# A change to a kernel

A Trainium2 kernel in Tile. Each change is traced through the code before it is run; then its result is given, and at the end why.

## The inputs

From the reference program:

~~~python
D_MODEL = 1024
BATCH = 1
SEQ = 256
DEPTH = 1
GRID_W = 64
CTX_LEN = 256
HGRN_HEADS = 4
HGRN_DK = 128
HGRN_DV = 128
HGRN_W = HGRN_HEADS * HGRN_DK
GLA_HEADS = 4
GLA_DK = 64
GLA_DV = 128
GLA_WK = GLA_HEADS * GLA_DK
GLA_WV = GLA_HEADS * GLA_DV
GLA_GATE_RANK = 16
GLA_GATE_NORMALIZER = 16.0
CHUNK = 64
IN_SIZES = (HGRN_W, HGRN_W, HGRN_W, HGRN_W, HGRN_W,
            GLA_WK, GLA_WK, GLA_WV, GLA_GATE_RANK, GLA_GATE_RANK, GLA_WV,
            D_MODEL, D_MODEL)
IN_DIM = sum(IN_SIZES)
N_EXPERTS = 32
TOP_K = 4
D_EXPERT = 1024
SWIGLU_LIMIT = 7.0
SWIGLU_ALPHA = 1.702
MOE_BLOCK = 256
NORM_EPS = 1e-6
kernel_name = "hybrid_hgrn2_gla_moe_prefix_dit"
_drawn_inputs = setup_inputs
def setup_inputs(seed: int = 0) -> dict:
    key = jax.random.key(seed)
    ks = jax.random.split(key, 27)
    nrm = lambda k, shape, s: jax.random.normal(k, shape, jnp.float32) * s
    gain = lambda k, shape: 1.0 + 0.02 * jax.random.normal(k, shape, jnp.float32)
    D, E, F = D_MODEL, N_EXPERTS, D_EXPERT
    return {
        "x": nrm(ks[0], (BATCH, SEQ, D), 1.0),
        "c": nrm(ks[1], (BATCH, D), 1.0),
        "ctx": nrm(ks[2], (BATCH, CTX_LEN, D), 1.0),
        "c_ctx": nrm(ks[3], (D,), 1.0),
        "w_ada": nrm(ks[4], (DEPTH, D, 6 * D), 0.5 * D ** -0.5),
        "b_ada": nrm(ks[5], (DEPTH, 6 * D), 0.01),
        "g_pre_mix": gain(ks[6], (DEPTH, D)),
        "g_post_mix": gain(ks[7], (DEPTH, D)),
        "g_pre_ffn": gain(ks[8], (DEPTH, D)),
        "g_post_ffn": gain(ks[9], (DEPTH, D)),
        "w_in": nrm(ks[10], (DEPTH, D, IN_DIM), D ** -0.5),
        "hgrn_lb": nrm(ks[11], (DEPTH + 1, 2, HGRN_W), 0.1),
        "hgrn_norm_w": gain(ks[12], (DEPTH, HGRN_DV)),
        "gla_gk_w2": nrm(ks[13], (DEPTH, 2, GLA_GATE_RANK, GLA_WK), GLA_GATE_RANK ** -0.5),
        "gla_gk_b": nrm(ks[14], (DEPTH, 2, GLA_WK), 0.1),
        "gla_norm_w": gain(ks[15], (DEPTH, GLA_DV)),
        "w_up_a": nrm(ks[16], (DEPTH, HGRN_W, D), HGRN_W ** -0.5),
        "w_up_b": nrm(ks[17], (DEPTH, GLA_WV, D), GLA_WV ** -0.5),
        "w_o": nrm(ks[18], (DEPTH, D, D), D ** -0.5),
        "w_router": nrm(ks[19], (DEPTH, D, E), D ** -0.5),
        "b_router": nrm(ks[20], (DEPTH, E), 0.01),
        "w_gate": nrm(ks[21], (DEPTH, E, D, F), D ** -0.5),
        "b_gate": nrm(ks[22], (DEPTH, E, F), 0.01),
        "w_up": nrm(ks[23], (DEPTH, E, D, F), D ** -0.5),
        "b_up": nrm(ks[24], (DEPTH, E, F), 0.01),
        "w_down": nrm(ks[25], (DEPTH, E, F, D), F ** -0.5),
        "b_down": nrm(ks[26], (DEPTH, E, D), 0.01),
    }
def setup_inputs(seed=0):
    import zlib
    import numpy as np
    out = dict(_drawn_inputs(seed))
    spreads = {}
    factors = {'g_post_mix': 4.354,
     'g_post_ffn': 8.0,
     'hgrn_norm_w': 7.767,
     'gla_norm_w': 4.674,
     'b_router': 2.9,
     'b_gate': 8.0,
     'b_up': 8.0,
     'b_down': 8.0}
    for name, (base, spread) in spreads.items():
        noise = np.random.default_rng([zlib.crc32(name.encode()), seed]).standard_normal(out[name].shape)
        drawn = base * np.exp(spread * noise) if base else spread * noise
        out[name] = __import__('jax').numpy.asarray(drawn.astype(out[name].dtype))
    for name, factor in factors.items():
        out[name] = (out[name] * factor).astype(out[name].dtype)
    return out
~~~

## The kernel

This version passes the check below. Parts that the changes do not touch are left out, as marked.

~~~python
from contextlib import ExitStack
import concourse.bass as bass
import concourse.tile as tile
from concourse import mybir
from concourse.masks import make_identity
from concourse._compat import with_exitstack
F32 = mybir.dt.float32
F32R = mybir.dt.float32r
I32 = mybir.dt.int32
U32 = mybir.dt.uint32
AF = mybir.ActivationFunctionType
ALU = mybir.AluOpType
AX = mybir.AxisListType
ENG = mybir.EngineType
PSUM = bass.MemoryType.PSUM
P = 128
D = 1024
KT = D // P
L = 256
T = 512
NB = T // P
EPS = 1e-6
NE = 32
SLOTS = 64
NG = 2
UNIT = 2048
RING_A = 3
RING_B = 7
RING_C = 6
C_QA, C_ZF, C_ZB, C_IA, C_OGA, C_QB, C_VB, C_R, C_OGB, C_MGA, C_MGB = (
# ... lines 31 to 40 left out
):
    nc = tc.nc
    dbg = dbg or (lambda name, ap: None)
    def bcast_row(ap, n):
        return bass.AP(tensor=ap.tensor, offset=ap.offset, ap=[[0, P], [1, n]])
    def mm(o, a, b, start, stop):
        nc.tensor.matmul(o, lhsT=a, rhs=b, start=start, stop=stop, skip_group_check=True)
    def mm3(o, a, b, start, stop):
        mm(o, a[0], b[0], start, False)
        mm(o, a[0], b[1], False, False)
        mm(o, a[1], b[0], False, stop)
    def tr(o, i, n=P):
        nc.tensor.transpose(o, i, ident[:n, :n])
    const = ctx.enter_context(tc.tile_pool(name="const", bufs=1, side="left"))
    rings = [ctx.enter_context(tc.tile_pool(name="ring_a", bufs=RING_A, side="left"))]
    slots = [0] * RING_A
    scan_ctx = ExitStack()
    scan = scan_ctx.enter_context(tc.tile_pool(name="scan", bufs=1, side="left"))
    mix_ctx = ExitStack()
    mix = mix_ctx.enter_context(tc.tile_pool(name="mix", bufs=1, side="right"))
    ps_ctx = ExitStack()
    pb = ps_ctx.enter_context(tc.tile_pool(name="pb", bufs=3, space=PSUM))
    px = ps_ctx.enter_context(tc.tile_pool(name="px", bufs=2, space=PSUM))
    psc = ps_ctx.enter_context(tc.tile_pool(name="psc", bufs=1, space=PSUM))
    po = ps_ctx.enter_context(tc.tile_pool(name="po", bufs=2, space=PSUM))
    stream = []
    loaded = {}
    at = {"load": 0, "take": 0, "done": 0, "turn": 0}
    def cols(key, w, c0, n=256):
        stream.append((key, w[:, c0:c0 + n].rearrange("(kt p) n -> p kt n", p=P)))
    def rows_(key, w, k0, n):
        stream.append((key, w[k0 * P:(k0 + n) * P, :].rearrange("(kt p) n -> p kt n", p=P)))
    def load_more():
        while at["load"] < min(at["done"] + len(slots), len(stream)):
            key, src = stream[at["load"]]
            pool = rings[slots[at["turn"] % len(slots)]]
            at["turn"] += 1
            t = pool.tile([P, UNIT], F32, name="wt")
            v = t.rearrange("p (k n) -> p k n", k=src.shape[1])
            nc.sync.dma_start(v, src)
            loaded[key] = v
            at["load"] += 1
    def grow(name, n):
        rings.append(ctx.enter_context(tc.tile_pool(name=name, bufs=n, side="left")))
        slots[:] = [len(rings) - 1] * n + slots[at["turn"] % len(slots):] + slots[:at["turn"] % len(slots)]
        at["turn"] = 0
    def take(key, hold=False):
        assert stream[at["take"]][0] == key, (stream[at["take"]][0], key)
        if not hold:
            at["done"] = at["take"]
        load_more()
        at["take"] += 1
        return loaded.pop(key)
    def both(name, w, c0):
        for h in range(2):
            cols(f"{name}{h}", w, c0 + 256 * h)
# ... lines 97 to 125 left out
        for nm, w in (("g", w_gate), ("u", w_up), ("d", w_down)):
            for k in range(4):
                rows_(f"{nm}{e}{k}", w[0, e], 2 * k, 2)
    rows = scan.tile([100, P], F32, name="rows")
# ... lines 130 to 134 left out
    x_sb = mix.tile([P, 2, D], F32, name="v_a")
    ctx_sb = mix.tile([P, 2, D], F32, name="v_b")
# ... lines 137 to 141 left out
    ident = const.tile([P, P], F32, name="ident")
    make_identity(nc, ident)
    ones = const.tile([P, P], F32, name="ones")
    nc.vector.memset(ones, 1.0)
    half = const.tile([P, 8], F32, name="half")
    nc.vector.memset(half, -0.5)
    mask_f = scan.tile([P, P], F32, name="mask_f")
    mask_b = scan.tile([P, P], F32, name="mask_b")
# ... lines 150 to 153 left out
    sel2 = const.tile([P, 2], F32, name="sel2")
# ... lines 155 to 157 left out
    rmask = scan.tile([P, T], F32, name="rmask")
    nc.vector.memset(rmask, 1.0)
    nc.vector.memset(rmask.rearrange("p (b t) -> p b t", t=P)[:, :, 0:1], 0.0)
    hmask = scan.tile([P, 2], F32, name="hmask")
    nc.vector.tensor_reduce(hmask, ident.rearrange("p (h j) -> p h j", h=2), axis=AX.X, op=ALU.add)
    pm = [scan.tile([P, 4, P], F32, name=f"pm{d}") for d in range(2)]
    for d in range(2):
        nc.gpsimd.memset(pm[d], 0.0)
    def rsqrt_mean(dst, ss, n):
        nc.vector.tensor_scalar(dst, ss, 1.0 / n, EPS, op0=ALU.mult, op1=ALU.add)
        nc.gpsimd.tensor_tensor(dst, dst, half[:, :dst.shape[1]], op=ALU.pow)
    par_ps = px.tile([P, 4, P], F32, name="px")
    tr(par_ps[:, 0, 0:100], rows, 100)
    par = const.tile([P, 100], F32, name="par")
# ... lines 172 to 174 left out
    cst = const.tile([P, KT, 32], F32, name="cst")
    nc.gpsimd.memset(cst, 0.0)
    csig = const.tile([P, 16], F32, name="csig")
# ... lines 178 to 181 left out
    xn_t = [scan.tile([P, KT // 2, T], F32, name=nm) for nm in ("lf", "cum")]
    for i in range(4):
        src = (x_sb if i < 2 else ctx_sb)[:, i % 2]
        xn = mix.tile([P, D], F32, name="xn", bufs=2)
        ss = const.tile([P, 1], F32, name="ss", bufs=4)
        nc.scalar.activation(xn, src, AF.Square, accum_out=ss)
        rs = const.tile([P, 1], F32, name="rs", bufs=4)
        rsqrt_mean(rs, ss, D)
        nc.vector.tensor_scalar(xn, src, rs, None, op0=ALU.mult)
        for g in range(2):
            pt = px.tile([P, 4, P], F32, name="px")
# ... lines 193 to 199 left out
    mod = const.tile([P, 48, 2], F32, name="mod")
    def ada_rows(j):
        ps = pb.tile([P, 512], F32, name="pb")
        for h in range(2):
            w = take(f"ada{j}{h}")
            for k in range(KT):
                g = 32 * (k % 4)
                mm(ps[g:g + 32, h * 256:(h + 1) * 256], cst[:, k, :], w[:, k, :], k < 4, k >= 4)
        ar = mix.tile([P, 512], F32, name="ar", bufs=2)
        nc.scalar.copy(ar, ps)
        return ar
    def ada_cols(j):
        ar = ada_rows(j)
        pc = px.tile([P, 4, P], F32, name="px")
        for cc in range(4):
            mm(pc[:, cc, 0:2], ar[:, cc * P:(cc + 1) * P], sel2, True, True)
        nc.vector.tensor_tensor(mod[:, 4 * j:4 * j + 4, :], pc[:, :, 0:2],
                                bada_t[:, 4 * j:4 * j + 4].unsqueeze(2).to_broadcast([P, 4, 2]), op=ALU.add)
    def ada_bcast(j, dst, gain):
        ar = ada_rows(j)
        pg = pb.tile([P, 512], F32, name="pb")
        mm(pg, sel2[:, 0:1].to_broadcast([P, P]), ar, True, True)
        s = slice(512 * (j % 2), 512 * (j % 2) + 512)
        br = mix.tile([P, 512], F32, name="ar", bufs=2)
        nc.scalar.dma_start(br, bcast_row(b_ada[0, 512 * j:512 * (j + 1)], 512))
        gr = mix.tile([P, D], F32, name="xn", bufs=2)[:, :512]
        nc.scalar.dma_start(gr, bcast_row(gain[0, s], 512))
        nc.vector.tensor_add(br, pg, br)
        nc.gpsimd.tensor_mul(dst[:, s], br, gr)
    for j in range(4):
        ada_cols(j)
    a1 = const.tile([P, KT, 2], F32, name="a1")
    nc.vector.scalar_tensor_tensor(a1, mod[:, 8:16, :], 1.0, gpre_t.unsqueeze(2).to_broadcast([P, KT, 2]),
                                   op0=ALU.add, op1=ALU.mult)
    h_hi = [mix.tile([P, KT, L], F32R, name=f"h_hi{s}") for s in range(2)]
    h_lo = [mix.tile([P, KT, L], F32R, name=f"h_lo{s}") for s in range(2)]
# ... lines 236 to 243 left out
    lmax = const.tile([P, 8], F32, name="lmax")
    nc.vector.tensor_max(lmax, lbv[:, 0], lbv[:, 1])
    lexp = const.tile([P, 2, 8], F32, name="lexp")
    nc.vector.tensor_sub(lexp, lbv, lmax.unsqueeze(1).to_broadcast([P, 2, 8]))
    nc.scalar.activation(lexp, lexp, AF.Exp)
    lsum = const.tile([P, 8], F32, name="lsum")
    nc.vector.tensor_add(lsum, lexp[:, 0], lexp[:, 1])
    nc.vector.reciprocal(lsum, lsum)
    lb = const.tile([P, 8], F32, name="lb")
    oml = const.tile([P, 8], F32, name="oml")
    nc.vector.tensor_mul(lb, lexp[:, 0], lsum)
    nc.vector.tensor_scalar(oml, lb, -1.0, 1.0, op0=ALU.mult, op1=ALU.add)
    def split(src):
        kk, n = src.shape[1:]
        pairs = []
        for k0 in range(0, kk, kk // 2):
            hi, lo = (mix.tile([P, kk // 2, n], F32R, name=nm, bufs=3) for nm in ("whi", "wlo"))
            s = src[:, k0:k0 + kk // 2]
            nc.scalar.copy(hi, s)
            nc.vector.tensor_sub(lo, s, hi.bitcast(F32))
            pairs += [(hi[:, k], lo[:, k]) for k in range(kk // 2)]
        return pairs
    def proj_t(key, both_streams, evac):
        w = split(take(key))
        n = 2 if both_streams else 1
        for m in range(2):
            ps = pb.tile([P, 512], F32, name="pb")
            c_ = slice(m * P, (m + 1) * P)
            for s in range(n):
                for k in range(KT):
                    mm3(ps[:, s * L:(s + 1) * L], (w[k][0][:, c_], w[k][1][:, c_]), (h_hi[s][:, k], h_lo[s][:, k]),
                        k == 0, k == KT - 1)
            evac(m, ps[:, :n * L])
    def proj_m(key, ntok, evac):
        w = split(take(key))
        for t in range(ntok):
            ps = pb.tile([P, 512], F32, name="pb")
            o = ps[:, :256]
            s = slice((t % 2) * P, (t % 2 + 1) * P)
            for k in range(KT):
                mm3(o, (h_hi[t // 2][:, k, s], h_lo[t // 2][:, k, s]), w[k], k == 0, k == KT - 1)
            evac(t, o)
    def decays(d, lf, n, kt, kk, q_t, esc, kscale):
        cum = scan.tile([P, 4, T], F32, name="cum")
# ... lines 288 to 296 left out
        tot = scan.tile([P, 4, NB], F32, name="tot")[:, :n]
        ref = scan.tile([P, 4, NB], F32, name="ref")[:, :n]
        wx = scan.tile([P, 3, n], F32, name="wx")
# ... lines 300 to 307 left out
        else:
            nc.vector.tensor_add(tot, cb[:, :, :, P - 1], lfb[:, :, :, P - 1])
            nc.vector.tensor_copy(ref[:, :, 0:2], cb[:, :, 0:2, P // 2])
            nc.vector.memset(ref[:, :, 2], 0.0)
            nc.vector.tensor_scalar(ref[:, :, 3], tot[:, :, 2], -1.0, None, op0=ALU.mult)
            nc.vector.tensor_sub(wx[:, 0], tot[:, :, 1], ref[:, :, 1])
            nc.vector.tensor_sub(wx[:, 2], tot[:, :, 0], ref[:, :, 0])
            nc.vector.tensor_add(wx[:, 1], wx[:, 2], tot[:, :, 1])
            nc.vector.tensor_add(wx[:, 2], wx[:, 2], ref[:, :, 1])
        rb = ref.unsqueeze(3).to_broadcast([P, n, NB, P])
        for g in range(n):
            if d == 0:
                nc.vector.tensor_tensor(cb[:, g], rb[:, g], cb[:, g], op=ALU.subtract)
            else:
                nc.vector.tensor_tensor(cb[:, g], cb[:, g], rb[:, g], op=ALU.subtract)
        qt = scan.tile([P, n, L], F32, name=f"qt{n}{d}")
        nc.scalar.activation(lf[:, :n], cum[:, :n], AF.Exp, scale=esc)
        nc.scalar.activation(qt, cum[:, :n, 0:L], AF.Exp, scale=-esc)
        ws = scan.tile([P, 3, 4], F32, name=f"ws{n}{d}")
        if n == 4:
            nc.scalar.activation(ws, wx, AF.Exp, scale=esc)
        else:
            nc.scalar.activation(wx, wx, AF.Exp, scale=esc)
            for hh in range(2):
                nc.vector.tensor_scalar(ws[:, :, hh::2], wx, hmask[:, hh:hh + 1], None, op0=ALU.mult)
        for g in range(n):
            if kscale is None:
                nc.vector.tensor_mul(kt[:, g], kk[:, g], lf[:, g])
            else:
                nc.vector.scalar_tensor_tensor(kt[:, g], kk[:, g], kscale[:, g:g + 1], lf[:, g],
                                               op0=ALU.mult, op1=ALU.mult)
        nc.vector.tensor_mul(qt, qt, q_t)
        return kt, qt, ws
    q_a = scan.tile([P, 4, L], F32, name="q_a")
    for h in range(2):
        proj_t(f"qa{h}", False, lambda m, o: nc.scalar.copy(q_a[:, 2 * h + m], o))
    br_a = []
    for d in range(2):
        sp = scan.tile([P, 4, T], F32, name=f"sp{d}")
        lf = scan.tile([P, 4, T], F32, name="lf")
        def evac_z(m, o):
            nc.scalar.activation(sp[:, 2 * h + m], o, AF.Sigmoid, scale=-1.0)
            nc.scalar.activation(lf[:, 2 * h + m], o, AF.Sigmoid)
        for h in range(2):
            proj_t(f"z{'fb'[d]}{h}", True, evac_z)
        for g in range(4):
            i = 4 * d + g
            nc.scalar.activation(lf[:, g], lf[:, g], AF.Ln, scale=oml[:, i:i + 1], bias=lb[:, i:i + 1])
        br_a.append(decays(d, lf, 4, sp, sp, q_a, 1.0, oml[:, 4 * d:4 * d + 4]))
    v_a = mix.tile([P, NB, 512], F32, name="v_a")
    for h in range(2):
        proj_m(f"ia{h}", NB, lambda t, o: nc.scalar.copy(v_a[:, t, h * 256:(h + 1) * 256], o))
    def states(br, n, v):
        gw = 4 // n
        res = []
        for d in range(2):
            kt, _, ws = br[d]
            first, second = (0, 1) if d == 0 else (1, 0)
            def keys_t(b):
                pt = px.tile([P, 4, P], F32, name="px")
                for g in range(n):
                    tr(pt[:, g], kt[:, g, b * P:(b + 1) * P])
                ks = scan.tile([P, 4, P], F32, name="ks", bufs=2)
                nc.scalar.copy(ks[:, :n], pt[:, :n])
                return ks
            def outer(blocks):
                kss = [keys_t(b) for b in blocks]
                p_ = px.tile([P, 4, P], F32, name="px")
                for g in range(n):
                    for i, b in enumerate(blocks):
                        mm(p_[:, g * gw:(g + 1) * gw, :], kss[i][:, g],
                           v[:, b, g * gw * P:(g + 1) * gw * P], i == 0, i == len(blocks) - 1)
                return p_
            def wb(i):
                return ws[:, i].unsqueeze(2).to_broadcast([P, 4, P])
            sc_ = outer((2, 3))
            s1 = scan.tile([P, 4, P], F32, name=f"s1{d}")
            s2 = scan.tile([P, 4, P], F32, name=f"s2{d}")
            nc.vector.tensor_tensor(s1, sc_, wb(0), op=ALU.mult)
            nc.vector.tensor_tensor(s2, sc_, wb(1), op=ALU.mult)
            xl = outer((first,))
            t_ = scan.tile([P, 4, P], F32, name="ks", bufs=2)
            nc.vector.tensor_tensor(t_, xl, wb(2), op=ALU.mult)
            nc.gpsimd.tensor_tensor(s2, s2, t_, op=ALU.add)
            res.append({first: s1, second: s2})
        return res
    def outputs(br, n, v, st, b, q_rhs):
        gw = 4 // n
        o = po.tile([P, 4, P], F32, name="po")
        ts_ = slice(b * P, (b + 1) * P)
        for d in range(2):
            kt, qt, _ = br[d]
            sc_ = psc.tile([P, 4, P], F32, name="psc")
            for g in range(n):
                mm(sc_[:, g * gw:(g + 1) * gw, :], kt[:, g, ts_], q_rhs(d, g, ts_), True, True)
            nc.vector.copy_predicated(
                pm[d], (mask_f, mask_b)[d].bitcast(I32).unsqueeze(1).to_broadcast([P, 4, P]), sc_)
            for g in range(n):
                mm(o[:, g * gw:(g + 1) * gw, :], qt[:, g, ts_], st[d][b][:, g * gw:(g + 1) * gw, :],
                   d == 0 and g == 0, False)
            for h in range(4):
                mm(o[:, h], pm[d][:, h], v[:, b, h * P:(h + 1) * P], False, d == 1 and h == 3)
        return o
    def gates(nm, nw):
        g_ = mix.tile([P, 2, 512], F32, name="og")
        nwb = scan.tile([P, P], F32, name="nw", bufs=2)
        nc.scalar.dma_start(nwb, bcast_row(nw[0], P))
        for h in range(2):
            def evac(t, o):
                s = g_[:, t, h * 256:(h + 1) * 256]
                nc.scalar.activation(s, o, AF.Sigmoid)
                nc.vector.tensor_mul(s, s, o)
                s = s.rearrange("p (h v) -> p h v", v=P)
                nc.gpsimd.tensor_tensor(s, s, nwb.unsqueeze(1).to_broadcast([P, 2, P]), op=ALU.mult)
            proj_m(f"{nm}{h}", 2, evac)
        return g_
    def readout(hl, o, b, gate):
        sq = scan.tile([P, 4, P], F32, name="ks", bufs=2)
        nc.scalar.activation(sq, o, AF.Square)
        ss = scan.tile([P, 4], F32, name="ss4", bufs=2)
        nc.vector.tensor_reduce(ss, sq, axis=AX.X, op=ALU.add)
        rs = scan.tile([P, 4], F32, name="rs4", bufs=2)
        rsqrt_mean(rs, ss, P)
        y = scan.tile([P, 4, P], F32, name="ks", bufs=2)
        nc.vector.tensor_tensor(y, o, rs.unsqueeze(2).to_broadcast([P, 4, P]), op=ALU.mult)
        nc.vector.tensor_tensor(y, y, gate[:, b].rearrange("p (h v) -> p h v", v=P), op=ALU.mult)
        pt = px.tile([P, 4, P], F32, name="px")
        for h in range(4):
            tr(pt[:, h], y[:, h])
        sl = slice(b * P, (b + 1) * P)
        nc.scalar.copy(hl[:, 0, :, sl], pt)
        nc.vector.tensor_sub(hl[:, 1, :, sl], pt, hl[:, 0, :, sl].bitcast(F32))
    st_a = states(br_a, 4, v_a)
    ada_cols(6)
    q_b = scan.tile([P, 2, L], F32, name="q_b")
    k_b = scan.tile([P, 2, T], F32, name="k_b")
    proj_t("qkb0", False, lambda m, o: nc.scalar.activation(q_b[:, m], o, AF.Copy, scale=0.125))
    proj_t("qkb1", True, lambda m, o: nc.scalar.copy(k_b[:, m], o))
    w_r = mix.tile([P, D], F32, name="xn", bufs=2).rearrange("p (k n) -> p k n", k=KT)
    nc.scalar.dma_start(w_r, w_in[0, :, C_R:C_R + P].rearrange("(kt p) n -> p kt n", p=P))
    w2 = mix.tile([32, 512], F32, name="ar", bufs=2).rearrange("p (d n) -> p d n", d=2)
# ... lines 449 to 452 left out
    ps = pb.tile([P, 512], F32, name="pb")
    for s in range(2):
        for k in range(KT):
            mm3(ps[:, s * L:(s + 1) * L], w[k], (h_hi[s][:, k], h_lo[s][:, k]),
                k == 0, k == KT - 1)
    r_t = scan.tile([32, T], F32, name="r_t")
    nc.scalar.copy(r_t, ps[0:32, :])
    ada_cols(7)
    br_b = []
    for d in range(2):
        al = scan.tile([P, 4, T], F32, name="lf")
        ab = scan.tile([P, 4, T], F32, name="cum")
        for g in range(2):
            ps = pb.tile([P, 512], F32, name="pb")
            mm(ps, w2[:, d, g * P:(g + 1) * P], r_t, True, True)
            nc.vector.tensor_scalar(al[:, g], ps, gkb_t[:, 2 * d + g:2 * d + g + 1], None, op0=ALU.add)
        nc.scalar.activation(ab[:, :2], al[:, :2], AF.Abs)
        nc.scalar.activation(ab[:, :2], ab[:, :2], AF.Exp, scale=-1.0)
        nc.scalar.activation(ab[:, :2], ab[:, :2], AF.Ln, bias=1.0)
        nc.vector.scalar_tensor_tensor(al[:, :2], al[:, :2], 0.0, ab[:, :2], op0=ALU.min, op1=ALU.subtract)
        kt2 = scan.tile([P, 2, T], F32, name=f"kt2{d}")
        br_b.append(decays(d, al, 2, kt2, k_b, q_b, 1.0 / 16.0, None))
    v_b = mix.tile([P, NB, 512], F32, name="v_b")
    for h in range(2):
        proj_m(f"vb{h}", NB, lambda t, o: nc.scalar.copy(v_b[:, t, h * 256:(h + 1) * 256], o))
    qbd = []
    for d in range(2):
        z = scan.tile([P, 2, 2, L], F32, name=("q_a", "qbd1")[d])
        nc.gpsimd.memset(z, 0.0)
        for hh in range(2):
            pr_ = slice(64 * hh, 64 * hh + 64)
            nc.gpsimd.tensor_copy(z[pr_, :, hh, :], br_b[d][1][pr_])
        qbd.append(z)
    ada_cols(8)
    og = gates("oga", hgrn_norm_w)
    y_a = mix.tile([P, 2, 4, L], F32R, name="h_hi1")
    for b in range(2):
        o = outputs(br_a, 4, v_a, st_a, b, lambda d, g, t: br_a[d][1][:, g, t])
        readout(y_a, o, b, og)
    ada_cols(9)
    st_b = states(br_b, 2, v_b)
    og = gates("ogb", gla_norm_w)
    y_b = mix.tile([P, 2, 4, L], F32R, name="h_lo1")
    for b in range(2):
        o = outputs(br_b, 2, v_b, st_b, b, lambda d, g, t: qbd[d][:, g, :, t])
        readout(y_b, o, b, og)
    scan_ctx.close()
    late = ctx.enter_context(tc.tile_pool(name="late", bufs=1, side="left"))
    grow("ring_b", RING_B)
    def merge_gate(dst, nm):
        n = int(nm[-1])
        for h in range(2):
            c0 = n * 512 + h * 256
            proj_m(f"{nm}{h}", 2, lambda t, o: nc.scalar.activation(dst[:, t, c0:c0 + 256], o, AF.Sigmoid))
    mga = mix.tile([P, 2, D], F32, name="v_a")
    mgb = mix.tile([P, 2, D], F32, name="v_b")
    gt1 = late.tile([P, D], F32, name="gt1")
    gt2 = late.tile([P, D], F32, name="gt2")
    x1 = late.tile([P, 2, D], F32, name="x1")
# ... lines 512 to 520 left out
    for i, (mg, y) in enumerate(((mga, y_a), (mgb, y_b))):
        for n in range(2):
            w = split(take(f"up{'ab'[i]}{n}"))
            for t in range(2):
                ps = pb.tile([P, 512], F32, name="pb")
                s = slice(t * P, (t + 1) * P)
                for k in range(4):
                    mm3(ps, (y[:, 0, k, s], y[:, 1, k, s]), w[k], k == 0, k == 3)
                s = slice(n * 512, (n + 1) * 512)
                nc.vector.tensor_mul(mg[:, t, s], mg[:, t, s], ps)
                if i:
                    nc.gpsimd.tensor_tensor(mga[:, t, s], mga[:, t, s], mg[:, t, s], op=ALU.add)
        if i == 0:
            ada_bcast(11, gt2, g_post_ffn)
    m_hi = mix.tile([P, KT, L], F32R, name="h_hi0")
    m_lo = mix.tile([P, KT, L], F32R, name="h_lo0")
    for t in range(2):
        for g in range(2):
            pt = px.tile([P, 4, P], F32, name="px")
            for k in range(4):
                tr(pt[:, k], mga[:, t, (4 * g + k) * P:(4 * g + k + 1) * P])
            sl = (slice(None), slice(4 * g, 4 * g + 4), slice(t * P, (t + 1) * P))
            nc.scalar.copy(m_hi[sl], pt)
            nc.vector.tensor_sub(m_lo[sl], pt, m_hi[sl].bitcast(F32))
    mo = mix.tile([P, 2, D], F32, name="v_b")
    mss = late.tile([P, 2, 4], F32, name="mss")
    for n in range(4):
        w = split(take(f"wo{n}"))
        for t in range(2):
            ps = pb.tile([P, 512], F32, name="pb")
            o = ps[:, :256]
            s = slice(t * P, (t + 1) * P)
            for k in range(KT):
                mm3(o, (m_hi[:, k, s], m_lo[:, k, s]), w[k], k == 0, k == KT - 1)
            sq = mix.tile([P, 512], F32, name="ar", bufs=2)
            nc.scalar.activation(sq[:, :256], o, AF.Square, accum_out=mss[:, t, n:n + 1])
            nc.vector.tensor_mul(mo[:, t, n * 256:(n + 1) * 256], o, gt1[:, n * 256:(n + 1) * 256])
    xn2 = late.tile([P, 2, D], F32, name="xn2")
    for t in range(2):
        ss = const.tile([P, 1], F32, name="ss", bufs=4)
        nc.vector.tensor_reduce(ss, mss[:, t], axis=AX.X, op=ALU.add)
        rs = const.tile([P, 1], F32, name="rs", bufs=4)
        rsqrt_mean(rs, ss, D)
        nc.vector.scalar_tensor_tensor(x1[:, t], mo[:, t], rs, x1[:, t], op0=ALU.mult, op1=ALU.add)
        ss2 = const.tile([P, 1], F32, name="ss", bufs=4)
        nc.scalar.activation(xn2[:, t], x1[:, t], AF.Square, accum_out=ss2)
        rs2 = const.tile([P, 1], F32, name="rs", bufs=4)
        rsqrt_mean(rs2, ss2, D)
        nc.vector.tensor_scalar(xn2[:, t], x1[:, t], rs2, None, op0=ALU.mult)
    dbg("x1", x1)
    before = mix.tile([P, P], F32, name="before")
    nc.gpsimd.affine_select(out=before, in_=ones, pattern=[[1, P]], compare_op=ALU.is_ge, fill=0.0,
                            base=-1, channel_multiplier=-1)
    a2 = late.tile([P, KT], F32, name="a2")
    nc.vector.scalar_tensor_tensor(a2, mod[:, 32:40, 0], 1.0, gffn_t, op0=ALU.add, op1=ALU.mult)
    sh2 = mod[:, 24:32, 0]
    wr = late.tile([P, KT, NE], F32, name="wr")
    nc.scalar.dma_start(wr, w_router[0].rearrange("(kt p) e -> p kt e", p=P))
    brt = mix.tile([P, NE], F32, name="brt")
    nc.scalar.dma_start(brt, bcast_row(b_router[0], NE))
    bias_t = []
    for nm, bsrc in (("bg", b_gate), ("bu", b_up)):
        bt = late.tile([P, 256], F32, name=nm)
        brow = mix.tile([P, 2, P], F32, name="ar", bufs=2)
        nc.scalar.dma_start(brow, bsrc[0].rearrange("e (r n) -> (e r) n", n=P).rearrange("(a p) n -> p a n", p=P))
        pt = px.tile([P, 4, P], F32, name="px")
        for a in range(2):
            tr(pt[:, a], brow[:, a])
        nc.vector.tensor_copy(bt, pt[:, 0:2].rearrange("p a n -> p (a n)"))
        bias_t.append(bt.rearrange("p (e h c) -> p e c h", h=2, c=4))
    h2_t = mix.tile([P, KT, L], F32, name="h_hi0")
    for t in range(2):
        for g in range(2):
            pt = px.tile([P, 4, P], F32, name="px")
            for k in range(4):
                kk = 4 * g + k
                tr(pt[:, k], xn2[:, t, kk * P:(kk + 1) * P])
            for k in range(4):
                kk = 4 * g + k
                if g:
                    nc.scalar.activation(h2_t[:, kk, t * P:(t + 1) * P], pt[:, k], AF.Identity,
                                         scale=a2[:, kk:kk + 1], bias=sh2[:, kk:kk + 1])
                else:
                    nc.vector.tensor_scalar(h2_t[:, kk, t * P:(t + 1) * P], pt[:, k], a2[:, kk:kk + 1],
                                            sh2[:, kk:kk + 1], op0=ALU.mult, op1=ALU.add)
    lg = mix.tile([P, 2, NE], F32, name="lg")
    for t in range(2):
        pl = psc.tile([P, 4, P], F32, name="psc")
        for k in range(KT):
            mm(pl[:, 0, :NE], h2_t[:, k, t * P:(t + 1) * P], wr[:, k], k == 0, k == KT - 1)
        nc.vector.tensor_add(lg[:, t], pl[:, 0, :NE], brt)
    dbg("lg", lg)
    iota_e = mix.tile([P, NE], F32, name="iota_e")
    nc.gpsimd.iota(iota_e, pattern=[[1, NE]], base=0, channel_multiplier=0,
                   allow_small_or_imprecise_dtypes=True)
    top = mix.tile([P, 2, 8], F32, name="top")
    idx = mix.tile([P, 2, 8], U32, name="idx")
    for t in range(2):
        nc.vector.max(top[:, t], lg[:, t])
        nc.vector.max_index(idx[:, t], top[:, t], lg[:, t])
    idf = mix.tile([P, 2, 4], F32, name="idf")
    nc.vector.tensor_copy(idf, idx[:, :, 0:4])
    pr = mix.tile([P, 2, 4], F32, name="pr")
    psum_ = mix.tile([P, 2], F32, name="psum_")
    nc.vector.tensor_tensor(pr, top[:, :, 0:4], top[:, :, 0:1].to_broadcast([P, 2, 4]), op=ALU.subtract)
    nc.scalar.activation(pr, pr, AF.Exp)
    nc.vector.tensor_reduce(psum_, pr, axis=AX.X, op=ALU.add)
    nc.vector.reciprocal(psum_, psum_)
    nc.vector.tensor_tensor(pr, pr, psum_.unsqueeze(2).to_broadcast([P, 2, 4]), op=ALU.mult)
    hit = mix.tile([P, 8, NE], F32, name="hit")
    nc.vector.tensor_tensor(hit, iota_e.unsqueeze(1).to_broadcast([P, 8, NE]),
                            idf.rearrange("p t k -> p (t k)").unsqueeze(2).to_broadcast([P, 8, NE]),
                            op=ALU.is_equal)
    sel = mix.tile([P, 2, NE], F32, name="sel")
    nc.vector.tensor_reduce(sel, hit.rearrange("p (t k) e -> p t e k", k=4), axis=AX.X, op=ALU.add)
    nc.vector.tensor_tensor(hit, hit, pr.rearrange("p t k -> p (t k)").unsqueeze(2).to_broadcast([P, 8, NE]),
                            op=ALU.mult)
    wgt = late.tile([P, 2, NE], F32, name="wgt")
    nc.vector.tensor_reduce(wgt, hit.rearrange("p (t k) e -> p t e k", k=4), axis=AX.X, op=ALU.add)
    pp = psc.tile([P, 4, P], F32, name="psc")
    mm(pp[:, 0, :NE], before, sel[:, 0], True, True)
    mm(pp[:, 1, :NE], ones, sel[:, 0], True, False)
    mm(pp[:, 1, :NE], before, sel[:, 1], False, True)
    mm(pp[:, 2, :NE], ones, sel[:, 0], True, False)
    mm(pp[:, 2, :NE], ones, sel[:, 1], False, True)
    pos = late.tile([P, 2, NE], F32, name="pos")
    nc.vector.scalar_tensor_tensor(pos, pp[:, 0:2, :NE], 1000.0, sel, op0=ALU.add, op1=ALU.mult)
    nc.vector.tensor_scalar(pos, pos, -1000.0, None, op0=ALU.add)
    more = late.tile([1, NE], I32, name="more")
    more_f = late.tile([1, 2, NE], F32, name="more_f")
    for i in range(2):
        nc.vector.tensor_scalar(more_f[:, i], pp[0:1, 2, :NE], float(SLOTS * (i + 1)), None, op0=ALU.is_gt)
    nc.vector.tensor_add(more, more_f[:, 0], more_f[:, 1])
    dbg("wgt", wgt)
# ... lines 655 to 658 left out
    moe = ctx.enter_context(tc.tile_pool(name="moe", bufs=1, side="right"))
    grow("ring_c", RING_C)
    qg = ctx.enter_context(tc.tile_pool(name="qg", bufs=1, space=PSUM))
    qt_ = ctx.enter_context(tc.tile_pool(name="qt_", bufs=2, space=PSUM))
    qx = ctx.enter_context(tc.tile_pool(name="qx", bufs=1, space=PSUM))
    qc = ctx.enter_context(tc.tile_pool(name="qc", bufs=2, space=PSUM))
    iota_s = late.tile([P, SLOTS], F32, name="iota_s")
    nc.gpsimd.iota(iota_s, pattern=[[1, SLOTS]], base=0, channel_multiplier=0,
                   allow_small_or_imprecise_dtypes=True)
    acc = moe.tile([P, 2, D], F32, name="acc")
    def gather(e0, n, off, tag):
        s = moe.tile([P, 2, n, SLOTS], F32, name="oh" + tag, bufs=2)
        for t in range(2):
            src = pos[:, t, e0:e0 + n]
            if off:
                sh = moe.tile([P, n], F32, name="shp" + tag, bufs=2)
                nc.vector.tensor_scalar(sh, src, float(-off), None, op0=ALU.add)
                src = sh
            nc.vector.tensor_tensor(s[:, t], iota_s.unsqueeze(1).to_broadcast([P, n, SLOTS]),
                                    src.unsqueeze(2).to_broadcast([P, n, SLOTS]), op=ALU.is_equal)
        xt = moe.tile([P, KT, n, SLOTS], F32, name="xt" + tag, bufs=1 if tag else 2)
        w_ = n * SLOTS
        per = 512 // (NG * SLOTS)
        for k2 in range(KT // per):
            pg = qx.tile([P, per, NG * SLOTS], F32, name="qx")
            for j in range(per):
                k = per * k2 + j
                for t in range(2):
                    mm(pg[:, j, :w_], xn2[:, t, k * P:(k + 1) * P],
                       s[:, t].rearrange("p e s -> p (e s)"), t == 0, t == 1)
            for j in range(per):
                k = per * k2 + j
                nc.scalar.activation(xt[:, k].rearrange("p e s -> p (e s)"), pg[:, j, :w_],
                                     AF.Identity, scale=a2[:, k:k + 1], bias=sh2[:, k:k + 1])
        return s, xt
    def expert(e, s, xt, wts):
        pw = moe.tile([P, 2, 2, SLOTS], F32, name="pw", bufs=2)
        for t in range(2):
            nc.vector.tensor_scalar(pw[:, t], s[:, t].unsqueeze(1).to_broadcast([P, 2, SLOTS]),
                                    wgt[:, t, e:e + 1], None, op0=ALU.mult)
        gu = []
        for i, nm in enumerate(("g", "u")):
            ps = qg.tile([P, 512], F32, name="q" + nm)
            for k in range(KT):
                w = wts(f"{nm}{e}{k // 2}")
                for h in range(2):
                    mm(ps[64 * h:64 * h + 64, :], xt[:, k], w[:, k % 2, h * 512:(h + 1) * 512],
                       k == 0, k == KT - 1)
            sb = moe.tile([P, 512], F32, name="gus", bufs=2)
            nc.scalar.copy(sb, ps)
            pt = qt_.tile([P, 4, 2, SLOTS], F32, name="qt_")
            for cc in range(4):
                tr(pt[:, cc].rearrange("p h s -> p (h s)"), sb[:, cc * P:(cc + 1) * P])
            r = moe.tile([P, 4, 2, SLOTS], F32, name="r" + nm, bufs=2)
            nc.vector.tensor_tensor(r, pt, bias_t[i][:, e].unsqueeze(3).to_broadcast([P, 4, 2, SLOTS]),
                                    op=ALU.add)
            gu.append(r)
        g, u = (a.rearrange("p c h s -> p (c h s)") for a in gu)
        nc.vector.tensor_scalar(g, g, 7.0, None, op0=ALU.min)
        nc.vector.tensor_scalar(u, u, 7.0, -7.0, op0=ALU.min, op1=ALU.max)
        sg = moe.tile([P, 512], F32, name="sg")
        nc.scalar.activation(sg, g, AF.Sigmoid, scale=1.702)
        nc.vector.tensor_mul(g, g, sg)
        nc.vector.scalar_tensor_tensor(u, u, 1.0, g, op0=ALU.add, op1=ALU.mult)
        act = gu[1]
        pt = qt_.tile([P, 4, 2, SLOTS], F32, name="qt_")
        ptv = pt.rearrange("p c h s -> p (c h s)")
        for t in range(2):
            tr(ptv[:, t * P:(t + 1) * P], pw[:, t].rearrange("p h s -> p (h s)"))
        pws = moe.tile([P, 2, P], F32, name="pws", bufs=2)
        nc.scalar.copy(pws.rearrange("p t n -> p (t n)"), ptv[:, 0:256])
        py = qx.tile([P, 512], F32, name="qy")
        for k in range(KT):
            w = wts(f"d{e}{k // 2}")
            for h in range(2):
                mm(py[64 * h:64 * h + 64, :], act[:, k % 4, k // 4], w[:, k % 2, h * 512:(h + 1) * 512],
                   k == 0, k == KT - 1)
        y = moe.tile([P, 512], F32, name="y", bufs=2)
        nc.scalar.copy(y, py)
        for t in range(2):
            for h in range(2):
                hp = slice(64 * h, 64 * h + 64)
                pc = qc.tile([P, 512], F32, name="qc")
                mm(pc, pws[hp, t], y[hp, :], True, True)
                sl = acc[:, t, h * 512:(h + 1) * 512]
                nc.vector.tensor_tensor(sl, pc, sl, op=ALU.add)
    def overflow(e, wts):
        v = {en: nc.values_load(more[0:1, e:e + 1], engines=(en,), min_val=0, max_val=2,
                                skip_runtime_bounds_check_because="a sum of two comparisons")
             for en in (ENG.PE, ENG.Activation, ENG.DVE)}
        for arm in tc.Switch(v, 3):
            for i in range((0, 1, 3)[arm]):
                s, xt = gather(e, 1, SLOTS * (i + 1), "o")
                expert(e, s[:, :, 0], xt[:, :, 0], wts)
    s4, xt4 = gather(0, NG, 0, "")
    bd = moe.tile([NE, D], F32, name="xt", bufs=2)
    nc.scalar.dma_start(bd, b_down[0])
    wt_ps = qx.tile([P, 512], F32, name="qx")
    for t in range(2):
        tr(wt_ps[:NE, t * P:(t + 1) * P], wgt[:, t])
    wt_t = moe.tile([NE, 2, P], F32, name="wt_t")
    nc.vector.tensor_copy(wt_t, wt_ps[:NE, 0:256].rearrange("p (t n) -> p t n", t=2))
    for t in range(2):
        for h in range(2):
            pc = qc.tile([P, 512], F32, name="qc")
            mm(pc, wt_t[:, t], bd[:, h * 512:(h + 1) * 512], True, True)
            nc.vector.tensor_copy(acc[:, t, h * 512:(h + 1) * 512], pc)
    for e in range(NE):
        if e and e % NG == 0:
            s4, xt4 = gather(e, NG, 0, "")
        at["done"] = at["take"]
        have = {}
        def wts(key):
            if key not in have:
                have[key] = take(key, hold=True)
            return have[key]
        expert(e, s4[:, :, e % NG], xt4[:, :, e % NG], wts)
        overflow(e, wts)
    dbg("acc", acc)
    for t in range(2):
        res = moe.tile([P, D], F32, name="xt", bufs=2)
        ss = const.tile([P, 1], F32, name="ss", bufs=4)
        nc.scalar.activation(res, acc[:, t], AF.Square, accum_out=ss)
        rs = const.tile([P, 1], F32, name="rs", bufs=4)
        rsqrt_mean(rs, ss, D)
        nc.vector.tensor_mul(acc[:, t], acc[:, t], gt2)
        nc.vector.scalar_tensor_tensor(res, acc[:, t], rs, x1[:, t], op0=ALU.mult, op1=ALU.add)
        nc.sync.dma_start(out[0, t * P:(t + 1) * P, :], res)
_INS = ["x", "c", "ctx", "c_ctx", "w_ada", "b_ada", "g_pre_mix", "g_post_mix", "g_pre_ffn", "g_post_ffn",
        "w_in", "hgrn_lb", "hgrn_norm_w", "gla_gk_w2", "gla_gk_b", "gla_norm_w", "w_up_a", "w_up_b", "w_o",
        "w_router", "b_router", "w_gate", "b_gate", "w_up", "b_up", "w_down", "b_down"]
def kernel(**inputs):
# ... lines 791 to 797 left out
    for name in _INS:
        a = _np.ascontiguousarray(inputs[name])
        arrays[f"in_{name}_dram"] = a
        args.append(nc.dram_tensor(f"in_{name}_dram", a.shape, _mybir.dt.from_np(a.dtype),
                                   kind="ExternalInput").ap())
    args.append(nc.dram_tensor("out_0_dram", (1, 256, 1024), _mybir.dt.float32, kind="ExternalOutput").ap())
    with _tile.TileContext(nc) as tc:
        kernel_body(tc, *args)
    r = _run(nc, [arrays], core_ids=[0])
    return r.results[0]["out_0_dram"]
~~~

## The check

Each version is built for the chip and then run in the instruction-level simulator with its race detector on. The run must end, and the outputs must be finite and agree with the reference within bounds. A version can fail by a data race, a semaphore race, a deadlock, NaN or inf, wrong values, a read of memory that it has not written, or a refusal by the build. The simulator fills memory that was never written with NaN and refuses most reads of bytes that still belong to an earlier tile. Tile gives a tile its slot at its first write; tiles of one tag take their slots in the order in which the code first writes them, while other ready work may be reordered; a deadlock over slots is found when the kernel is built.

## Change 1, to the kernel above

~~~diff
--- before.py
+++ after.py
@@ -666,8 +666,8 @@
     nc.gpsimd.iota(iota_s, pattern=[[1, SLOTS]], base=0, channel_multiplier=0,
                    allow_small_or_imprecise_dtypes=True)
     acc = moe.tile([P, 2, D], F32, name="acc")
-    def gather(e0, n, off, tag):
-        s = moe.tile([P, 2, n, SLOTS], F32, name="oh" + tag, bufs=2)
+    def one_hot(e0, n, off, tag):
+        s = moe.tile([P, 2, n, SLOTS], F32, name="oh" + tag, bufs=1 if tag else 2)
         for t in range(2):
             src = pos[:, t, e0:e0 + n]
             if off:
@@ -676,65 +676,73 @@
                 src = sh
             nc.vector.tensor_tensor(s[:, t], iota_s.unsqueeze(1).to_broadcast([P, n, SLOTS]),
                                     src.unsqueeze(2).to_broadcast([P, n, SLOTS]), op=ALU.is_equal)
-        xt = moe.tile([P, KT, n, SLOTS], F32, name="xt" + tag, bufs=1 if tag else 2)
-        w_ = n * SLOTS
-        per = 512 // (NG * SLOTS)
-        for k2 in range(KT // per):
-            pg = qx.tile([P, per, NG * SLOTS], F32, name="qx")
-            for j in range(per):
-                k = per * k2 + j
-                for t in range(2):
-                    mm(pg[:, j, :w_], xn2[:, t, k * P:(k + 1) * P],
-                       s[:, t].rearrange("p e s -> p (e s)"), t == 0, t == 1)
-            for j in range(per):
-                k = per * k2 + j
-                nc.scalar.activation(xt[:, k].rearrange("p e s -> p (e s)"), pg[:, j, :w_],
-                                     AF.Identity, scale=a2[:, k:k + 1], bias=sh2[:, k:k + 1])
-        return s, xt
-    def expert(e, s, xt, wts):
+        return s
+    def gather(xt, s, r):
+        w_ = xt.shape[2] * SLOTS
+        pg = qx.tile([P, 4, NG * SLOTS], F32, name="qx")
+        for j in range(4):
+            k = 4 * r + j
+            for t in range(2):
+                mm(pg[:, j, :w_], xn2[:, t, k * P:(k + 1) * P], s[:, t].rearrange("p e s -> p (e s)"),
+                   t == 0, t == 1)
+        for j in range(4):
+            k = 4 * r + j
+            nc.scalar.activation(xt[:, k].rearrange("p e s -> p (e s)"), pg[:, j, :w_],
+                                 AF.Identity, scale=a2[:, k:k + 1], bias=sh2[:, k:k + 1])
+    def half_products(ps, x_, w, k0):
+        for k in range(2):
+            for h in range(2):
+                mm(ps[64 * h:64 * h + 64, :], x_(k0 + k), w[:, k, h * 512:(h + 1) * 512],
+                   k0 + k == 0, k0 + k == KT - 1)
+    def turned(sb, i, e):
+        pt = qt_.tile([P, 4, 2, SLOTS], F32, name="qt_")
+        for cc in range(4):
+            tr(pt[:, cc].rearrange("p h s -> p (h s)"), sb[:, cc * P:(cc + 1) * P])
+        r = moe.tile([P, 4, 2, SLOTS], F32, name="rg" if i == 0 else "ru", bufs=2)
+        nc.vector.tensor_tensor(r, pt, bias_t[i][:, e].unsqueeze(3).to_broadcast([P, 4, 2, SLOTS]), op=ALU.add)
+        return r, r.rearrange("p c h s -> p (c h s)")
+    def expert(e, s, xt, wts, fill=(), before_u=(), before_d=()):
         pw = moe.tile([P, 2, 2, SLOTS], F32, name="pw", bufs=2)
         for t in range(2):
             nc.vector.tensor_scalar(pw[:, t], s[:, t].unsqueeze(1).to_broadcast([P, 2, SLOTS]),
                                     wgt[:, t, e:e + 1], None, op0=ALU.mult)
-        gu = []
-        for i, nm in enumerate(("g", "u")):
-            ps = qg.tile([P, 512], F32, name="q" + nm)
-            for k in range(KT):
-                w = wts(f"{nm}{e}{k // 2}")
-                for h in range(2):
-                    mm(ps[64 * h:64 * h + 64, :], xt[:, k], w[:, k % 2, h * 512:(h + 1) * 512],
-                       k == 0, k == KT - 1)
-            sb = moe.tile([P, 512], F32, name="gus", bufs=2)
-            nc.scalar.copy(sb, ps)
-            pt = qt_.tile([P, 4, 2, SLOTS], F32, name="qt_")
-            for cc in range(4):
-                tr(pt[:, cc].rearrange("p h s -> p (h s)"), sb[:, cc * P:(cc + 1) * P])
-            r = moe.tile([P, 4, 2, SLOTS], F32, name="r" + nm, bufs=2)
-            nc.vector.tensor_tensor(r, pt, bias_t[i][:, e].unsqueeze(3).to_broadcast([P, 4, 2, SLOTS]),
-                                    op=ALU.add)
-            gu.append(r)
-        g, u = (a.rearrange("p c h s -> p (c h s)") for a in gu)
-        nc.vector.tensor_scalar(g, g, 7.0, None, op0=ALU.min)
-        nc.vector.tensor_scalar(u, u, 7.0, -7.0, op0=ALU.min, op1=ALU.max)
-        sg = moe.tile([P, 512], F32, name="sg")
-        nc.scalar.activation(sg, g, AF.Sigmoid, scale=1.702)
-        nc.vector.tensor_mul(g, g, sg)
-        nc.vector.scalar_tensor_tensor(u, u, 1.0, g, op0=ALU.add, op1=ALU.mult)
-        act = gu[1]
+        pg = qg.tile([P, 512], F32, name="qg")
+        for j in range(4):
+            half_products(pg, lambda k: xt[:, k], wts(f"g{e}{j}"), 2 * j)
+            if j == 1:
+                for f in fill:
+                    f()
+        gs = moe.tile([P, 512], F32, name="gus", bufs=2)
+        nc.scalar.copy(gs, pg)
+        pu = qg.tile([P, 512], F32, name="qu")
+        for j in range(4):
+            half_products(pu, lambda k: xt[:, k], wts(f"u{e}{j}"), 2 * j)
+            if j == 1:
+                _, g = turned(gs, 0, e)
+                nc.vector.tensor_scalar(g, g, 7.0, None, op0=ALU.min)
+                sg = moe.tile([P, 512], F32, name="sg")
+                nc.scalar.activation(sg, g, AF.Sigmoid, scale=1.702)
+                nc.vector.tensor_mul(g, g, sg)
+        us = moe.tile([P, 512], F32, name="gus", bufs=2)
+        nc.scalar.copy(us, pu)
         pt = qt_.tile([P, 4, 2, SLOTS], F32, name="qt_")
         ptv = pt.rearrange("p c h s -> p (c h s)")
         for t in range(2):
             tr(ptv[:, t * P:(t + 1) * P], pw[:, t].rearrange("p h s -> p (h s)"))
         pws = moe.tile([P, 2, P], F32, name="pws", bufs=2)
         nc.scalar.copy(pws.rearrange("p t n -> p (t n)"), ptv[:, 0:256])
+        act, u = turned(us, 1, e)
+        nc.vector.tensor_scalar(u, u, 7.0, -7.0, op0=ALU.min, op1=ALU.max)
+        nc.vector.scalar_tensor_tensor(u, u, 1.0, g, op0=ALU.add, op1=ALU.mult)
+        for f in before_d:
+            f()
         py = qx.tile([P, 512], F32, name="qy")
-        for k in range(KT):
-            w = wts(f"d{e}{k // 2}")
-            for h in range(2):
-                mm(py[64 * h:64 * h + 64, :], act[:, k % 4, k // 4], w[:, k % 2, h * 512:(h + 1) * 512],
-                   k == 0, k == KT - 1)
+        for j in range(4):
+            half_products(py, lambda k: act[:, k % 4, k // 4], wts(f"d{e}{j}"), 2 * j)
         y = moe.tile([P, 512], F32, name="y", bufs=2)
         nc.scalar.copy(y, py)
+        return y, pws
+    def scatter(y, pws):
         for t in range(2):
             for h in range(2):
                 hp = slice(64 * h, 64 * h + 64)
@@ -748,9 +756,16 @@
              for en in (ENG.PE, ENG.Activation, ENG.DVE)}
         for arm in tc.Switch(v, 3):
             for i in range((0, 1, 3)[arm]):
-                s, xt = gather(e, 1, SLOTS * (i + 1), "o")
-                expert(e, s[:, :, 0], xt[:, :, 0], wts)
-    s4, xt4 = gather(0, NG, 0, "")
+                s = one_hot(e, 1, SLOTS * (i + 1), "o")
+                xt = moe.tile([P, KT, 1, SLOTS], F32, name="xto")
+                for r in range(2):
+                    gather(xt, s, r)
+                scatter(*expert(e, s[:, :, 0], xt[:, :, 0], wts))
+    def new_group(e):
+        return one_hot(e, NG, 0, ""), moe.tile([P, KT, NG, SLOTS], F32, name="xt", bufs=2)
+    s4, xt4 = new_group(0)
+    for r in range(2):
+        gather(xt4, s4, r)
     bd = moe.tile([NE, D], F32, name="xt", bufs=2)
     nc.scalar.dma_start(bd, b_down[0])
     wt_ps = qx.tile([P, 512], F32, name="qx")
@@ -758,22 +773,34 @@
         tr(wt_ps[:NE, t * P:(t + 1) * P], wgt[:, t])
     wt_t = moe.tile([NE, 2, P], F32, name="wt_t")
     nc.vector.tensor_copy(wt_t, wt_ps[:NE, 0:256].rearrange("p (t n) -> p t n", t=2))
-    for t in range(2):
-        for h in range(2):
-            pc = qc.tile([P, 512], F32, name="qc")
-            mm(pc, wt_t[:, t], bd[:, h * 512:(h + 1) * 512], True, True)
-            nc.vector.tensor_copy(acc[:, t, h * 512:(h + 1) * 512], pc)
+    def start_acc():
+        for t in range(2):
+            for h in range(2):
+                pc = qc.tile([P, 512], F32, name="qc")
+                mm(pc, wt_t[:, t], bd[:, h * 512:(h + 1) * 512], True, True)
+                nc.vector.tensor_copy(acc[:, t, h * 512:(h + 1) * 512], pc)
+    pending = start_acc
     for e in range(NE):
-        if e and e % NG == 0:
-            s4, xt4 = gather(e, NG, 0, "")
         at["done"] = at["take"]
         have = {}
         def wts(key):
             if key not in have:
                 have[key] = take(key, hold=True)
             return have[key]
-        expert(e, s4[:, :, e % NG], xt4[:, :, e % NG], wts)
+        i = e % NG
+        if i == 0 and e + NG < NE:
+            ahead = []
+            def first():
+                ahead.extend(new_group(e + NG))
+                gather(ahead[1], ahead[0], 0)
+            nxt = [first, lambda: gather(ahead[1], ahead[0], 1)]
+        done = expert(e, s4[:, :, i], xt4[:, :, i], wts, fill=(pending,),
+                      before_d=(nxt[i],) if e + NG - i < NE else ())
         overflow(e, wts)
+        pending = (lambda d: lambda: scatter(*d))(done)
+        if i == NG - 1 and e + 1 < NE:
+            s4, xt4 = ahead
+    pending()
     dbg("acc", acc)
     for t in range(2):
         res = moe.tile([P, D], F32, name="xt", bufs=2)
~~~

### Trace

1. Hunks in order.
- `gather` becomes `one_hot` (tags `oh`, `oho`, the latter with 1 buffer) and `gather(xt, s, r)` (tag `qx`, four chunks of `xt`).
- New `half_products` (two k steps) and `turned` (tags `qt_`, `rg`, `ru`).
- `expert` takes `fill`, `before_u`, `before_d`, turns g inside the u products, and returns `y, pws`.
- `scatter` holds the former tail (`qc`, `acc`).
- `overflow` makes its own `xto` and scatters at once. `new_group` makes a pair, `oh` and `xt`.
- `start_acc` is deferred. The loop gathers the next group ahead and defers each scatter by one expert.

2. `one_hot`. It writes both t planes of `s` before returning. With `off` nonzero, `sh` is written from `pos` and then used; the offsets are 64, 128 and 192 in arm 2. Does one buffer of `oho` suffice? Its readers are the gather matmuls and the `pw` multiplies of the same pass, and both are coded before the next pass's `one_hot`. The release never depends on the new tile.

3. `gather`. r=0 covers k=0..3 and r=1 covers k=4..7, so all KT=8 chunks are written. `pg` is [128, 4, 128] fp32, 2048 bytes, one bank. Each j runs start at t=0 and stop at t=1 before the next j starts. The Trainium skill's PSUM page says that `first_mm` clears the bits of the whole bank and leaves the data, so finished columns survive. `w_` is `xt.shape[2] * SLOTS`: 128 for a group, 64 for overflow. The argument order agrees: `gather(xt4, s4, r)`, `gather(xt, s, r)` and `gather(ahead[1], ahead[0], 0)`, where `new_group` returns (s, xt).

4. `half_products`. For j=0, k0=0: k=0 starts and k=1 does not. For j=1, k0=2. For j=3, k0=6: k0+k=7 stops. The weight is `w[:, k, ...]` of `g{e}{j}`, formerly `k // 2` and `k % 2`, so the rows are identical. h=0 writes partitions 0-63 and h=1 writes 64-127, separate quadrants, so the start of h=1 does not clear h=0's bits.

5. Does the `fill` at j=1 disturb the open group in `qg`? It runs `scatter` or `start_acc`, whose matmuls write `qc` tiles. Those are other banks, and a zero region is one bank, so the bits in `qg` stay set. Likewise `turned(gs, 0, e)` writes a `qt_` bank while `qu` is open. The bank count is qg+qu 2, qt_ 2, qx+qy 2, qc 2, total 8, as before.

6. Values in `expert`. `g` is bound at j=1 of the u loop, clamped, and multiplied by `sg`; it outlives the loop as a view of `rg`. `us` is then copied from the finished `pu`. `act, u = turned(us, 1, e)` gives the tile and its flat view; u is clamped to ±7, then becomes (u+1)·g. The bias index i is 0 for g and 1 for u. The down lhsT is still `act[:, k % 4, k // 4]`. `gus` holds `gs` and `us` in two buffers. `qt_` is used three times with two buffers, and each use's reader (DVE, ACT, DVE) is coded before the third allocation needs it. `before_u` is never used.

7. Weights. Takes run g0..3, u0..3, d0..3, which is the stream order, and neither `fill` nor `before_d` calls `take`. At e=0, `at["done"]` equals the take index and the window of 3+7+6=16 exceeds the 12 taken. At e=1 the loads reuse slots whose readers, overflow(0) included, are already coded. Overflow finds all 12 keys in `have`, so no load falls inside an arm.

8. The `xt` tag, two buffers. First writes: xt(0), then `bd`, then xt(2) inside expert 0's `before_d`. At that point xt(0) is still owed to expert 1. Is the other slot free? `bd` is last read in `start_acc`, which runs as `fill` at j=1 of expert 0's g, earlier than `before_d`. Its release needs only PE and the `qc` evacuations on DVE, all coded earlier. Slots come from a free pool, so xt(2) takes bd's slot. At e=2, xt(4) needs xt(0)'s slot, last read in expert 1's u products. At e=28, xt(30) needs xt(26)'s, done at e=27. `res` at the end needs a slot from xt(28), released. No cycle.

9. The `oh` tag: s(0) is read by expert 1's `pw`, and s(2) is written in expert 0, giving two live. s(4) at e=2 follows the last read of s(0). Closed.

10. Can the deferred `y` and `pws` starve overflow? y(e) stays live through `overflow(e)`, occupying one of two slots. y(e-1) was scattered in e's `fill`, so the other is free. Arm 2 makes three more y tiles: each is scattered by `scatter(*expert(...))` before the next pass, so the second slot turns over three times. `pws` does the same. A strict rotation of slots would hit the held one at the second pass, but allocation is from the free slots, so this does not follow. y(e+1) is written after e+1's `fill` has read y(e).

11. Crossing the Switch: xt(2) is half written before overflow(0), k=0..3, and k=4..7 is written in expert 1's `before_d`. Its first reader is expert 2, so both halves precede it. The arms touch `xto` and `oho`, not `xt` and `oh`; both share the `qx` bank tag, whose evacuations are coded right after each gather.

12. Closures. `first` is called during expert(e) with the same e, so `e + NG` is 2 at e=0, 16 at e=14 and 30 at e=28. At e=1, `nxt[1]` uses the same `ahead`, then `s4, xt4 = ahead`. Conditions: e=28 gives 30<32, e=29 gives 29+2-1=30<32, e=30 and e=31 give 32, so `()`. At e=31 no swap. `pending` binds `done` through `d`, so late binding does no harm, and `pending()` after the loop scatters expert 31.

13. Is `acc` initialised before an addition? `start_acc` uses `tensor_copy` over all four halves during expert 0; overflow(0) adds later, and scatter(0) later still. Only the order of the additions changes, a rounding difference. The final `pending()` precedes the read of `acc`.

14. Operands: one_hot and the clamps on DVE, sigmoid and copies on ACT, transposes on PE into fp32 PSUM. DVE has at most one PSUM input in `turned` and in `scatter`. Space shrinks by one `oho` buffer (2·64·4 = 512 bytes). The left-out lines of `decays` and `kernel` are not in this region.

15. Weighing: no wrong index, missing writer or slot cycle was found. The riskiest new accesses are the `xt` of the next group, taken while `bd` and xt(0) share its tag, closed by `fill=(pending,)` standing before `before_d`; and the `y` held over arm 2, closed by the immediate scatter there. The forecast is a pass, with the remaining risk in a slot deadlock.

Verdict before the run: it passes the check (chance of passing: 88 in 100).

### Result

The version deadlocked.

~~~text
DeadlockException: Deadlock detected!
Tile wt_4499 (needed by I-4500, InstDMACopy from kernel.py::80) is waiting for a slot of tag 'wt' (without tag= or offset=, a tile's tag is its name) of pool 'ring_b' (bufs=7); all of that tag's slots are held by wt_3180, wt_3219, wt_3229, wt_3249, wt_3289, wt_3559, wt_3849.
Tile pws_4060 (needed by I-3970, BassTileSwitchBlock from kernel.py::757) is waiting for a slot of tag 'pws' (without tag= or offset=, a tile's tag is its name) of pool 'moe' (bufs=2); only 1 of that tag's slots is held (by pws_3914), but this control-flow block can't start until as many are free as its body uses.
If the tiles on a line above must be live at the same time, raise bufs= for their tag or give some of them another tag.
  line 831, in kernel: with _tile.TileContext(nc) as tc:
~~~

## Trying a fix

Tag `pws` has 2 slots, and `pws_3914` holds one. The message says that the Switch block I-3970, which needs `pws_4060`, cannot start until as many slots are free as its body uses; its arms call `expert`, whose `pws` has `bufs=2`. `done` keeps `pws` and `y` alive through `overflow(e, wts)`, because `pending` scatters them only in the next expert's `fill`, coded after the block. Block and release wait on each other. The seven held `wt` slots in `ring_b` are a consequence, since the block still reads its weights from six of them and the seventh holds a weight of expert 1, coded after the block. Step 10 let slots turn over inside the arms, but the block can't start until they are free beforehand. `y` has the same slip. A repair must keep held tiles out of the body's tags; separate tags do so without added space.

~~~diff
--- before.py
+++ after.py
@@ -702,5 +702,5 @@
         nc.vector.tensor_tensor(r, pt, bias_t[i][:, e].unsqueeze(3).to_broadcast([P, 4, 2, SLOTS]), op=ALU.add)
         return r, r.rearrange("p c h s -> p (c h s)")
-    def expert(e, s, xt, wts, fill=(), before_u=(), before_d=()):
+    def expert(e, s, xt, wts, fill=(), before_u=(), before_d=(), tag=""):
         pw = moe.tile([P, 2, 2, SLOTS], F32, name="pw", bufs=2)
         for t in range(2):
@@ -730,5 +730,5 @@
         for t in range(2):
             tr(ptv[:, t * P:(t + 1) * P], pw[:, t].rearrange("p h s -> p (h s)"))
-        pws = moe.tile([P, 2, P], F32, name="pws", bufs=2)
+        pws = moe.tile([P, 2, P], F32, name="pws" + tag, bufs=1)
         nc.scalar.copy(pws.rearrange("p t n -> p (t n)"), ptv[:, 0:256])
         act, u = turned(us, 1, e)
@@ -740,5 +740,5 @@
         for j in range(4):
             half_products(py, lambda k: act[:, k % 4, k // 4], wts(f"d{e}{j}"), 2 * j)
-        y = moe.tile([P, 512], F32, name="y", bufs=2)
+        y = moe.tile([P, 512], F32, name="y" + tag, bufs=1)
         nc.scalar.copy(y, py)
         return y, pws
@@ -761,5 +761,5 @@
                 for r in range(2):
                     gather(xt, s, r)
-                scatter(*expert(e, s[:, :, 0], xt[:, :, 0], wts))
+                scatter(*expert(e, s[:, :, 0], xt[:, :, 0], wts, tag="o"))
     def new_group(e):
         return one_hot(e, NG, 0, ""), moe.tile([P, KT, NG, SLOTS], F32, name="xt", bufs=2)
~~~

The arms now use `pwso` and `yo`, which nothing holds when a block starts. One slot each suffices: a pass scatters before the next pass begins, and in the main loop `fill` scatters expert e before expert e+1 writes `pws` or `y`. Space is unchanged: two tags of one buffer replace one of two. The tags `oh` and `xt`, which also live across the block, are not used inside it. A second hidden deadlock or value fault remains the main risk. Chance of passing: 88 in 100.

The patched version passed the check.

The run confirms that separate tags let the build finish and the outputs agree; the patched version was not run on a chip. For the check the patch cures the fault, since held and arm tiles no longer share tags. It gives up the second buffer of `pws` and `y`. "A repair must" is too strong: the message also offers to "raise bufs=". The `y` hunk was not tested alone.

## Why change 1 failed

The deciding rule stands in the message: a control-flow block starts only when "as many are free as its body uses", so slots that would turn over inside an arm do not help before the start. In the passing kernel the `pc`/`acc` tail stood inside `expert`, so no `pws` or `y` tile had a read left past the Switch.

On a chip. The build stops while the instructions are being ordered, so no program exists and nothing reaches a chip.

The trace in hindsight. Step 10 asked the right question and closed it wrongly: "A strict rotation of slots would hit the held one at the second pass, but allocation is from the free slots, so this does not follow." It assumed that it is enough for tiles inside an arm to take slots one by one, as in straight code. Tile schedules the contents of a conditional as a discrete unit, which should have left the suspicion open.

Step 11 is also incomplete. It lists `xto`, `oho` and `qx` for the arms, but omits `pws` and `y`, the tags shared with tiles live over the Switch. Step 7's order of weight readers is right, but the readers in overflow cannot run while the block is stopped. Step 15 named the held `y` and relied on the immediate scatter, which happens only inside a block that never starts.

To carry over. When a change defers a tile's last read past a control-flow block of Tile, such as a Switch, list every tag the block's body allocates and check that the tiles held outside leave free as many slots as the whole body uses, not just the one needed next.
